# A change to a kernel

A Trainium2 kernel in raw Bass. Each change is traced through the code before it is run; then its result is given, and at the end why.

## The inputs

From the reference program:

~~~python
D_MODEL = 1024
BATCH = 1
SEQ = 512
DEPTH = 2
N_META = 16
N_A_LAYERS = DEPTH // 2
N_B_LAYERS = DEPTH - N_A_LAYERS
NORM_EPS = 1e-6
GDN_QK_HEADS = 8
GDN_V_HEADS = 16
GDN_DK = 128
GDN_DV = 128
GDN_CONV = 4
GDN_CHUNK = 64
GDN_QK_W = GDN_QK_HEADS * GDN_DK
GDN_V_W = GDN_V_HEADS * GDN_DV
GDN_CONV_W = 2 * GDN_QK_W + GDN_V_W
GDN_IN_W = GDN_CONV_W + GDN_V_W + 2 * GDN_V_HEADS
MLA_HEADS = 16
MLA_NOPE = 128
MLA_ROPE = 64
MLA_V = 128
MLA_Q_RANK = 256
MLA_KV_RANK = 128
MLA_QK = MLA_NOPE + MLA_ROPE
MLA_V_W = MLA_HEADS * MLA_V
MLA_IN_W = MLA_Q_RANK + MLA_V_W
ROPE_THETA = 10000.0
Q_BLOCK = 128
DEPTH_2 = 1
CTX_LEN = 256
GRID_W = 64
EPS = 1e-6
MIX_WIDTH = D_MODEL
GLA_WIDTH = MIX_WIDTH // 2
DIFF_WIDTH = MIX_WIDTH - GLA_WIDTH
GLA_HEADS = 4
GLA_DV = GLA_WIDTH // GLA_HEADS
GLA_DK = GLA_DV // 2
GLA_QK = GLA_HEADS * GLA_DK
GLA_GATE_RANK = 16
GLA_GATE_NORM = 16.0
GLA_CHUNK = 64
DIFF_HEADS = 4
DIFF_DV = DIFF_WIDTH // DIFF_HEADS
DIFF_DH = DIFF_DV // 2
def setup_inputs(seed=0):
    out = dict(first_inputs(seed))
    for name, value in second_inputs(seed + 1).items():
        if name != "x":
            out[name + "_2"] = value
    return out
def setup_inputs(seed=0):
    import zlib
    import numpy as np
    out = dict(_drawn_inputs(seed))
    spreads = {}
    factors = {'post_norm': 2.68,
     'gdn_out_norm': 2.867,
     'kv_norm': 4.585,
     'kv_latent_norm': 3.91,
     'mla_q_latent_norm': 8.0,
     'ctx_2': 2.813,
     'b_mod_2': 7.285,
     'norm1_g_2': 8.0,
     'gla_gate_up_2': 3.482,
     'gla_gate_bias_2': 8.0,
     'gla_norm_g_2': 8.0,
     'diff_q_norm_g_2': 8.0,
     'diff_k_norm_g_2': 8.0,
     'diff_lambda_q_2': 64.0,
     'diff_lambda_k_2': 8.0,
     'diff_norm_g_2': 64.0,
     'norm2_g_2': 8.0}
    for name, (base, spread) in spreads.items():
        noise = np.random.default_rng([zlib.crc32(name.encode()), seed]).standard_normal(out[name].shape)
        drawn = base * np.exp(spread * noise) if base else spread * noise
        out[name] = __import__('jax').numpy.asarray(drawn.astype(out[name].dtype))
    for name, factor in factors.items():
        out[name] = (out[name] * factor).astype(out[name].dtype)
    return out
~~~

## The kernel

This version passes the check below. Parts that the changes do not touch are left out, as marked.

~~~python
from contextlib import ExitStack
import concourse.bass as bass
import numpy as np
from concourse import mybir
F32 = mybir.dt.float32
ALU = mybir.AluOpType
ACT = mybir.ActivationFunctionType
AX = mybir.AxisListType
P = 128
D = 1024
KD = D // P
SEQ = 512
# ... lines 13 to 16 left out
NCH = L // C
HC = NCH // 2
EPS = 1e-6
QK_HEADS, V_HEADS = 8, 16
GDN_Z = 4096
GDN_BA = 6144
B16 = 16
B32 = 32
NB16 = -(-C // B16)
MATS = 2 * NCH
# ... lines 27 to 50 left out
def _tables():
# ... lines 52 to 60 left out
    put("level", ((i % B32 >= B16)[:, None] & (j < B16)[None, :]).astype(np.float32))
# ... lines 62 to 117 left out
    VEC_ROWS[_name] = (_at, _n)
    _at += _n
assert _at == P
GDN_SIDES = 189
REUSED = {
    "ms2": ("w_d", 48), "ti": ("ds_d", 40), "lam_mm": ("o_d", 48), "dnms": ("sso", 0),
    "dpv": ("kk", 16),
    "invU": ("act_g", 8), "glog": ("invA", 24), "gktr": ("invB", 24), "gsum": ("xin0", 16), "gsil": ("xin1", 16), "gla_sq": ("xin2", 16), "gla_ms": ("xin3", 16),
    "grow_out": ("const2_in", 16), "go_t": ("sq0_sum", 5), "sq2_d": ("oe_d", 48), "lat_u": ("r2_d", 8), "rs2_d": ("r2_d", 24),
    "xm_d": ("silu", 32), "te": ("r_d", 8), "dnln": ("dt_d", 8),
# ... lines 128 to 134 stand in the diff
    "gla_r": ("ms0", 1), "gcopy": ("rev", 16), "gla_l": ("rr", 9), "lam_d": ("csil_z", 2),
    "ropq_in": ("nrow_in", 112), "tab2_in": ("nrow_in", 128), "row_out": ("const2_in", 112), "mrow_in": ("vec_in", 48), "grow_in": ("const_in", 16), "gfin": ("hn0", 8), "fs_d": ("mx", 64), "sqa_d": ("msq", 17), "fp_d": ("pn", 64), "fv_d": ("pt", 64), "ft_d": ("tr", 64),
    "op_d": ("sc", 64), "ov_d": ("ex", 64), "os_d": ("pj", 88), "ot_d": ("pev", 80), "modt_d": ("dve_g", 2), "prot": ("dve_g", 26), "lrl": ("rstd0", 1), "mo_t": ("sq0_sum", 21),
}
CREDITED = ("og_d", "hid_d", "xo_d", "out_st")
class Chain:
    def __init__(self, eng, sem):
        self.eng, self.sem, self.base, self.n = eng, sem, 0, 0
    def link(self, ins):
        ins.then_inc(self.sem, 1)
        self.n += 1
        self.eng.wait_ge(self.sem, self.base + self.n)
    def enter(self, i, per, start):
        self.base, self.n = i * per + start, 0
    def leave(self, per):
        assert self.n == per, (self.n, per)
def two_blocks(nc, t):
    ctx = ExitStack()
    with ctx:
        def sb(name, n):
            return ctx.enter_context(nc.sbuf_tensor(name, [P, n], F32))
        def sem(name):
            return ctx.enter_context(nc.semaphore(name))
# ... lines 158 to 218 left out
        R = [scr[:, a + k * 2 * L:a + (k + 1) * 2 * L] for k in range(8)]
# ... lines 220 to 228 left out
        TUc = R[6][0:C, 0:2 * MATS * B32].rearrange("p (w n) -> p w n", w=2)
        Tw, Uw = (R[6][0:3 * B32, k * MATS * B32:(k + 1) * MATS * B32] for k in range(2))
        P6 = R[6][2 * B32:C, 0:MATS * 64]
        T64 = res[0:64, 4 * L:4 * L + MATS * 64]
        Pc = R[7][0:C, 0:MATS * B32]
        Kc = R[7][0:3 * B32, MATS * B32:2 * MATS * B32]
        W16 = R[7][0:MATS * NB16, 2 * MATS * B32:2 * MATS * B32 + B16 * B16]
        outer = R[6][0:MATS * NB16, 2 * MATS * B32:2 * MATS * B32 + B16 * B16 // 4]
# ... lines 237 to 256 left out
        ROWS = [slice(0, B32), slice(B32, 2 * B32), slice(2 * B32, C)]
        def blk(ap, m, r, q):
            return ap[r, m * C + q.start:m * C + q.stop]
        def blks(ap, r, q):
            return ap.rearrange("p (m n) -> p m n", m=MATS)[r, :, q]
# ... lines 262 to 266 left out
        FOLDS = (4, QK_HEADS - 1)
        EARLY_ROWS = ("w0a", "w0b", "w1a", "w1b")
        LAST_SIDE = ("z1a", "z1b", "w1a", "w1b")
        def beside(i, l, part):
            nxt = i + 1 < QK_HEADS
# ... lines 272 to 285 left out
        def scan_side(i):
            if i + 1 == QK_HEADS:
# ... lines 288 to 292 left out
        for i_ in range(QK_HEADS):
            for l_ in range(1, 7):
                for part_ in range(2):
                    SIDE += [(x, n_) for x, n_, _, b_ in beside(i_, l_, part_)
                             if b_ == (KD if x in DENSE else EARLY if x in EARLY_ROWS else 1)]
            SIDE += scan_side(i_)
        SIDE += [("mt", FOLDS[1])] + [(x, QK_HEADS - 1) for x in OUT_MEANS]
# ... lines 300 to 304 left out
        for k_, x_ in enumerate(SIDE):
# ... lines 306 to 309 left out
            elif k_ < SMALL0 or x_[0] in DENSE + EARLY_ROWS or x_[0] in OUT_MEANS and x_[1] == QK_HEADS - 1:
# ... lines 311 to 326 left out
                k -= 1
            return SIDE[k] if k >= 0 else None
        def gate_no(name):
            return 2 * int(name[1]) + HAB.index(name[2]) + 1
        def bounded_no(n):
            return 5 + 3 * n
        names = """const_in const2_in vec_in xin0 xin1 xin2 xin3 c_act sq0_done ms0 rstd0 hn0 ba_mm ba_ev gate_gc
            s0 s1 s2 wm_in side_mm side_ev conv silu sq_d r_d gincl_d dperm dsc dtr dnsq
            dmin_d dt_d qk_d kk oss dnr lam_e nprep attn_d gscan invA invB invP invT ks_d t_d w_d vn_d vk_d ds_d
            st_d o_d oe_d sqo_d sso r2_d og_d act_chain dve_chain act_g dve_g go0 go1 go2 go3 gout
            gout_ev go_sq go_acc go_ms go_rstd gres mres act_chain2 dve_chain2 msq mms mrstd mhn md_in md_mm
# ... lines 338 to 344 stand in the diff
            return s[name], n + REUSED.get(name, (None, 0))[1] + (name in CREDITED)
        def credit(eng, names):
            for name in names:
                eng.sem_inc(s[name], 1)
        nrow = nc.dram_tensor("norm_rows", (QK_HEADS, 4, HALF), F32, kind="Internal").ap()
        mrow = nc.dram_tensor("mean_rows", (QK_HEADS, 4, HALF), F32, kind="Internal").ap()
        grow = nc.dram_tensor("gate_rows", (V_HEADS, L), F32, kind="Internal").ap()
        pair16 = nc.dram_tensor("pair_blocks", (MATS, NB16 * B16, B16), F32, kind="Internal").ap()
        inv16 = nc.dram_tensor("inverse_blocks", (MATS, NB16 * B16, B16), F32, kind="Internal").ap()
        w_gdn = t["gdn_w_in"][0].rearrange("(k p) n -> p k n", p=P)
        w_mod = t["w_mod_2"][0].rearrange("(k p) n -> p k n", p=P)
        def wslot(k, n, kt=KD):
            return slot[k][:, 0:kt * n].rearrange("p (k n) -> p k n", k=kt)
        act_link = dve_link = None
        block = ctx.enter_context(nc.Block())
# ... lines 360 to 399 left out
        HALVES = (slice(0, HALF), slice(HALF, L))
        WHOLE = (slice(0, SEQ),)
# ... lines 402 to 448 left out
        def gemm_out_dve(dve, gain, y, h):
# ... lines 450 to 452 left out
            def square_sum(j):
                dve.wait_ge(*up("go_sq", j + 1))
                x = slice(0, L) if j < 4 else HALVES[(j - 4) // 4]
# ... lines 456 to 484 left out
            dve.wait_ge(*up("h_in", 16))
# ... lines 486 to 530 left out
        def meta_blocks(b):
            r = slice(32 * b, 32 * b + 32)
# ... lines 533 to 564 left out
        def z_S(p):
            _, A12, A21, _ = z_w(p)
# ... lines 567 to 595 left out
        TOKEN_HALVES = (slice(0, SEQ // 2), slice(SEQ // 2, SEQ))
        M_UNITS = [(m_, slice(0, SEQ)) for m_ in range(4)] + [(m_, x_) for x_ in TOKEN_HALVES for m_ in range(4, KD)]
# ... lines 598 to 630 left out
        def mla_pe(pe):
# ... lines 632 to 639 left out
            def q_down(k, h):
                x = (slice(N_META, HALF), HALVES[1])[h]
# ... lines 642 to 678 left out
            def piece(h, kind, part=None):
# ... lines 680 to 705 left out
                elif kind[0] == "z":
                    A11, A12, _, A22 = z_w(p)
# ... lines 708 to 717 left out
                elif kind in ("ka", "kb"):
                    x = slice(0, KEYS[1]) if kind == "ka" else slice(KEYS[1], L)
# ... lines 720 to 744 left out
            def score(n, q):
# ... lines 746 to 750 left out
                x = slice(q * P, (q + 1) * P)
# ... lines 752 to 839 left out
            for j in range(2, len(M_UNITS)):
# ... lines 841 to 844 left out
                if j == 6:
                    pe.wait_ge(*up("sqs_d", 1))
# ... lines 847 to 850 left out
                if j == 10:
                    pe.wait_ge(*up("sqs_d", 2))
                    mm(PS[:, 6, CTX:SEQ], const("mean_d"), sq2[:, 0, CTX:SEQ], start=True, stop=True).then_inc(s["ms2"], 1)
                out_rows(j, range(8, 16))
        def mla_act(act):
            A = nc.scalar.activation
            chain = Chain(act, s["act_chain2"])
            link = chain.link
            residual_squares(act, 1)
            act.wait_ge(*up("mms", 1))
            link(A(two(mrs), halves(6), ACT.Ln, bias=eps))
# ... lines 862 to 872 left out
            def piece(h, kind):
# ... lines 874 to 888 left out
                elif kind in ("ka", "kb"):
                    x = slice(0, KEYS[1]) if kind == "ka" else slice(KEYS[1], L)
# ... lines 891 to 961 left out
            def out_scale(h):
                x = TOKEN_HALVES[h]
                act.wait_ge(*up("mo_ms", h + 1))
                link(A(grs[:, x], PS[:, 3, x], ACT.Ln, bias=eps))
                A(grs[:, x], grs[:, x], ACT.Exp, scale=-0.5).then_inc(s["mo_rstd"], 1)
            def in_scale(n):
                x = XM_PARTS[n]
                act.wait_ge(*up("ms2", n + 1))
                link(A(rs2[:, x], PS[:, 6, (0, CTX, 0)[n]:(0, CTX, 0)[n] + CTX], ACT.Ln, bias=eps))
# ... lines 971 to 1003 left out
        def mla_dve(dve):
            V = nc.vector
            chain = Chain(dve, s["dve_chain2"])
            link = chain.link
# ... lines 1008 to 1025 left out
            V.tensor_copy(ckm.rearrange("p (m n) -> p m n", m=4)[:, :, 0:N_META],
                          ckv[:, 0:N_META].rearrange("p (o n) -> p o n", o=1).broadcast_to([P, 4, N_META])).then_inc(s["latn"], 1)
# ... lines 1028 to 1038 left out
            def rotate(p):
                of = piece_no(2 * p, "qr")
                raw, o = PS[:, item_bank(2 * p, "qr"), :], qr_b[p % 2]
                lo, hi = slice(0, 64), slice(64, P)
# ... lines 1043 to 1048 left out
            def maximum(n, q):
# ... lines 1050 to 1052 left out
                link(V.tensor_tensor(dia, dia, const("causal"), ALU.add))
                link(V.tensor_reduce(nm[:, k:k + 1], scores(q), AX.X, ALU.max))
                V.tensor_scalar(nms[:, k:k + 1], nm[:, k:k + 1], -MLA_SCALE, None, ALU.mult).then_inc(s["mx"], 1)
            def normalise(n, q):
                k = 4 * (n % 2) + q
                dve.wait_ge(*up("ex", order_no(n, q)))
                link(V.reciprocal(prec[:, k:k + 1], psum_[:, k:k + 1]))
# ... lines 1060 to 1063 left out
            def gate_weight_sums(p):
# ... lines 1065 to 1067 left out
                link(V.tensor_tensor(S1, A21, A22, ALU.add))
                V.tensor_tensor(S3, A11, A21, ALU.subtract)
                link(V.tensor_tensor(S2, S1, A11, ALU.subtract))
                V.tensor_tensor(S4, A12, S2, ALU.subtract).then_inc(s["zsum_d"], 1)
# ... lines 1072 to 1089 left out
            for n in range(MLA_HEADS):
# ... lines 1091 to 1117 left out
                if n == 0:
                    V.tensor_tensor(z_T[3], z_T[1], x_z[2], ALU.subtract).then_inc(s["zsum_d"], 1)
# ... lines 1120 to 1148 left out
            def squares_sum(n):
# ... lines 1150 to 1153 left out
                V.tensor_tensor(sq2[:, 0, x], sq2[:, 0, x], sq2[:, 1, x], ALU.add).then_inc(s["sqs_d"], 1)
# ... lines 1155 to 1194 left out
            for k in range(KD):
# ... lines 1196 to 1198 left out
                if 2 <= k:
                    dve.wait_ge(*up("sq2_d", KD + k + 1))
                    if k > 2:
                        dve.wait_ge(*up("sqs_d", k))
                    if k < 7:
                        V.tensor_tensor(sq2[:, 0, x], sq2[:, 0, x], sq2[:, k - 1, x], ALU.add).then_inc(s["sqs_d"], 1)
# ... lines 1205 to 1301 left out
        IN_SLOTS = [(1536, 32, "down"), (256, 256, "gk"), (0, 256, "gq"), (2080, 256, "dk"), (512, 256, "gv"),
                    (768, 256, "gv"), (1568, 256, "dq"), (1824, 256, "dq"), (2336, 256, "dk"), (2592, 256, "dv"),
                    (2848, 256, "dv"), (1024, 256, "gr"), (1280, 256, "gr")]
        IN_TILES = []
        seen = {}
        for n_, (_, w_, kind_) in enumerate(IN_SLOTS):
# ... lines 1308 to 1428 left out
        def b2_sp(sp):
            def in_slot(n):
                at, w, _ = IN_SLOTS[n]
# ... lines 1432 to 1466 left out
            for u in range(2, KF):
                sp.wait_ge(*up("fi_mm", f_no(u - 2, 7)))
# ... lines 1469 to 1474 left out
            def store(m):
                sp.wait_ge(*up("xo_d", m + 1))
                sp.dma_start(t["out"][m * P:(m + 1) * P, :], xo[m]).then_inc(s["out_st"], 16)
            for u in range(2):
                sp.wait_ge(*up("fo_mm", 7 * u + 7))
# ... lines 1480 to 1484 left out
            sp.wait_ge(*up("out_st", 16 * KD))
        def b2_pe(pe):
            mm = nc.tensor.matmul
            def in_rows(n, part, ka, kb):
                sl, kind, m, _ = IN_TILES[n]
# ... lines 1490 to 1509 left out
            pe.wait_ge(*up("sqs_d", 7))
# ... lines 1511 to 1515 left out
            def tile(n, ka, kb):
                sl, kind, m, _ = IN_TILES[n]
# ... lines 1518 to 1524 left out
                if ka == 0:
# ... lines 1526 to 1530 left out
                    if n == DKB:
                        pe.wait_ge(*up("snap_d", 10))
# ... lines 1533 to 1591 left out
            def ktr(z, part):
                b = pair("ktr", 2 * z + part)
                pe.wait_ge(*up("kdd_d", z + 1))
# ... lines 1595 to 1598 left out
            def gds(z, n):
# ... lines 1600 to 1604 left out
                if i >= 2:
                    pe.wait_ge(*up("snap_d", i - 1))
# ... lines 1607 to 1612 left out
            def out(h):
                b = pair("out", h)
                if h == 0:
                    pe.wait_ge(*up("gattn", 1))
                    pe.wait_ge(*up("gcopy", 4))
                    pe.wait_ge(*up("snap_d", 10))
# ... lines 1619 to 1634 left out
            def ms(j):
                for n in (2 * j, 2 * j + 1):
                    _, q2, w, _ = tiles8[n]
# ... lines 1638 to 1647 left out
            def perm(j):
                b = pair("perm", j)
                for n in (2 * j, 2 * j + 1):
                    x, _, w, _ = tiles8[n]
# ... lines 1652 to 1727 left out
            def ffn_product(u, j):
# ... lines 1729 to 1759 left out
                ins.then_inc(s["fi_mm"], 1)
# ... lines 1761 to 1764 left out
            def out_product(u, q, a, b):
                for k in range(KH):
                    ins = mm(PS[:, q, 0:QTR], a[:, k, :], b[:, k, :], start=(k == 0), stop=(k == KH - 1))
                ins.then_inc(s["fo_mm"], 1)
# ... lines 1769 to 1797 left out
        def b2_act(act):
            A = nc.scalar.activation
            chain = Chain(act, s["act_chain3"])
            link = chain.link
# ... lines 1802 to 1837 left out
            def kd_a(z):
                act.wait_ge(*up("gde", 2 * z + 1))
# ... lines 1840 to 1875 left out
            def sq(j):
# ... lines 1877 to 1880 left out
                for n in (2 * j, 2 * j + 1):
                    x, q2, _, _ = tiles8[n]
                    act.wait_ge(*up("te", te_no("dq", n) if n < 4 else te_no("dk", n - 4)))
                    A(q2, x, ACT.Square).then_inc(s["dnsq"], 1)
            def ln(j):
                for n in (2 * j, 2 * j + 1):
                    _, q2, w, _ = tiles8[n]
# ... lines 1888 to 1894 left out
                for n in (2 * j, 2 * j + 1):
                    _, q2, _, _ = tiles8[n]
# ... lines 1897 to 1940 left out
            def first_product(u):
                b = u % 2
                act.wait_ge(*up("fi_mm", f_no(u, 1)))
# ... lines 1944 to 1957 left out
            for u in range(KF):
# ... lines 1959 to 1962 left out
                A(f_g[b], f_g[b], ACT.Silu).then_inc(s["sg_d"], 1)
            for u in range(KD // 2):
                act.wait_ge(*up("fo_mm", 7 * u + 1))
# ... lines 1966 to 1968 left out
        def b2_dve(dve):
            V = nc.vector
            chain = Chain(dve, s["dve_chain3"])
            link = chain.link
# ... lines 1973 to 1992 left out
            def kd_a(z):
# ... lines 1994 to 1998 left out
                TT(kdd.rearrange("p k (c n) -> p k c n", n=P), cz[:, :, :, e:e + 1].broadcast_to([P, 2, 6, P]), cz,
                   ALU.subtract).then_inc(s["gde"], 1)
            def kd_b(z):
                dve.wait_ge(*up("gdx", 3 * z + 1))
                TT(kdd, kdd, gk, ALU.mult).then_inc(s["kdd_d"], 1)
                dve.wait_ge(*up("gdx", 3 * z + 3))
                TT(qdec[:, z], qdec[:, z], gq, ALU.mult).then_inc(s["gde"], 1)
# ... lines 2006 to 2010 left out
            def lv_a(n):
# ... lines 2012 to 2019 left out
                TT(E[:, :, :, ki, :], ref, cx[:, :, :, ki, :], ALU.subtract).then_inc(s["gexp_in"], 1)
# ... lines 2021 to 2045 left out
            def gds(z, n):
# ... lines 2047 to 2052 left out
                if n > 0:
                    dve.wait_ge(*up("snap_d", i))
# ... lines 2055 to 2063 left out
                ins.then_inc(s["snap_d"], 1)
# ... lines 2065 to 2074 left out
            def nx(j):
                for n in (2 * j, 2 * j + 1):
                    x, q2, _, g = tiles8[n]
# ... lines 2078 to 2080 left out
            def perm(j):
                for n in (2 * j, 2 * j + 1):
                    x, _, w, _ = tiles8[n]
# ... lines 2084 to 2097 left out
            def mixture(u):
# ... lines 2099 to 2102 left out
                rr = dst[:, 20 + 4 * (u % 2):22 + 4 * (u % 2)]
# ... lines 2104 to 2147 left out
            def weight_sums(u):
# ... lines 2149 to 2154 left out
                TT(S2, S1, G1, ALU.subtract).then_inc(s["fs_d"], 2)
                dve.wait_ge(*up("fs_d", 4 * u + 3))
                TT(S4, G2, S2, ALU.subtract).then_inc(s["fs_d"], 1)
# ... lines 2158 to 2181 left out
            def token_sums(k):
                dve.wait_ge(*up("xm2_d", KD + 2 * k + 2))
                TT(T3[:, k, :], f_x(1, 1)[:, k, :], T1[:, k, :], ALU.subtract).then_inc(s["ft_d"], 1)
# ... lines 2185 to 2192 left out
            TT(T1, T1, f_x(0, 0), ALU.subtract).then_inc(s["ft_d"], 1)
            dve.wait_ge(*up("ft_d", 8))
            TT(T4, f_x(1, 0), T2, ALU.subtract).then_inc(s["ft_d"], 1)
            for u in range(KF):
                b = u % 2
                dve.wait_ge(*up("fp_d", u + 1))
                dve.wait_ge(*up("fi_mm", f_no(u, 2)))
                TT(f_v[b], f_bank(u, 1), f_p1[b], ALU.add).then_inc(s["fv_d"], 1)
                dve.wait_ge(*up("fi_mm", f_no(u, 3)))
                dve.wait_ge(*up("fv_d", 7 * u + 1))
                TT(f_w[b], f_bank(u, 2), f_v[b], ALU.add).then_inc(s["fv_d"], 1)
                dve.wait_ge(*up("fi_mm", f_no(u, 4)))
# ... lines 2205 to 2209 left out
                dve.wait_ge(*up("fi_mm", f_no(u, 5)))
                TT(f_g[b][:, 0:QTR], f_bank(u, 0), f_p1[b], ALU.add).then_inc(s["fv_d"], 1)
                dve.wait_ge(*up("fi_mm", f_no(u, 6)))
                TT(f_g[b][:, QTR:SEQ], f_bank(u, 1), f_w[b], ALU.add).then_inc(s["fv_d"], 1)
                dve.wait_ge(*up("fi_mm", f_no(u, 7)))
# ... lines 2215 to 2217 left out
                dve.wait_ge(*up("sg_d", u + 1))
                TT(hid[:, u, :], f_g[b], f_up[b], ALU.mult).then_inc(s["hid_d"], 1)
                if u >= KH:
# ... lines 2221 to 2224 left out
                    TT(T3, h1, T1, ALU.subtract).then_inc(s["ot_d"], 1)
                    dve.wait_ge(*up("ot_d", n + 1))
                    TT(T1, T1, hid[:, k, 0:QTR], ALU.subtract).then_inc(s["ot_d"], 1)
                    dve.wait_ge(*up("ot_d", n + 2))
                    TT(T2, h1, T1, ALU.subtract).then_inc(s["ot_d"], 1)
                    dve.wait_ge(*up("ot_d", n + 3))
                    TT(T4, h0, T2, ALU.subtract).then_inc(s["ot_d"], 1)
            def out_sums(u, part):
                A11, A12, A21, A22 = o_w_of(u)
                S1, S2, S3, S4 = o_S
                if part == 0:
# ... lines 2236 to 2238 left out
                    TT(S2, S1, A11, ALU.subtract).then_inc(s["os_d"], 1)
                    TT(S3, A11, A21, ALU.subtract).then_inc(s["os_d"], 1)
                else:
                    dve.wait_ge(*up("os_d", 4 * u + 2))
                    TT(S4, A12, S2, ALU.subtract).then_inc(s["os_d"], 1)
            out_sums(0, 0)
            out_sums(0, 1)
            for u in range(KD // 2):
                x0, x1 = xo[2 * u], xo[2 * u + 1]
                def sum_(o, q, x, product, own=None):
                    dve.wait_ge(*up("fo_mm", 7 * u + product))
# ... lines 2250 to 2252 left out
                def finish(m, x, own):
                    dve.wait_ge(*up("ov_d", 7 * u + own))
                    V.scalar_tensor_tensor(out=x, in0=x, scalar=modb[:, MG2 + m, 0:1], in1=hx[:, m, :], op0=ALU.mult,
                                           op1=ALU.add).then_inc(s["xo_d"], 1)
# ... lines 2257 to 2270 left out
        @block.sync
        def _(sp):
            credit(sp, ["out_st"])
            sp.dma_start(CT[:, 0:FIRST_W], t["tables"][:, 0:FIRST_W]).then_inc(s["const_in"], 16)
            for g in range(4):
                x = slice(2 * g * L, 2 * (g + 1) * L)
# ... lines 2277 to 2294 left out
            def blocks(q):
                w = min(B16, C - B16 * q)
                return slice(B16 * q, B16 * q + w), w
            def pairs_out(n):
                sp.wait_ge(*up("nprep", n + 1))
                for q in range(NB16):
                    x, w = blocks(q)
                    sp.dma_start(pair16[:, x, 0:w].rearrange("m j i -> j m i"),
                                 NT[x].rearrange("p (m n) -> p m n", m=MATS)[:, :, x]).then_inc(s["nd_out"], 16)
                sp.wait_ge(*up("nd_out", 16 + 16 * NB16 * (n + 1)))
                sp.dma_start(W16, pair16.rearrange("m (q j) i -> (m q) (j i)", q=NB16)).then_inc(s["nd_in"], 16)
            def inverses_in(n):
                sp.wait_ge(*up("sv_d", n + 1))
                sp.dma_start(inv16.rearrange("m (q j) i -> (m q) (j i)", q=NB16), W16).then_inc(s["nu_out"], 16)
                sp.wait_ge(*up("nu_out", 16 * (n + 1)))
                for q in range(NB16):
                    x, w = blocks(q)
                    at = B16 * (q % 2)
                    sp.dma_start(Kc[x].rearrange("p (m n) -> p m n", m=MATS)[:, :, at:at + w],
                                 inv16[:, x, 0:w].rearrange("m j i -> j m i")).then_inc(s["nu_in"], 16)
# ... lines 2315 to 2326 left out
            sp.wait_ge(*up("csil_z", 2))
            sp.dma_start(pair16.rearrange("m r i -> (m r i)").rearrange("(p n) -> p n", p=NB16 * B16), Kc[:, 0:MATS * B16])\
# ... lines 2329 to 2335 left out
            for i in range(QK_HEADS):
                if i + 1 < QK_HEADS:
# ... lines 2338 to 2348 left out
                if i + 2 < QK_HEADS:
                    used("kb", i + 1)
                    qk_weights(i + 2)
                if i + 1 < QK_HEADS:
# ... lines 2353 to 2356 left out
                if i + 2 < QK_HEADS:
                    used("v1b", i + 1)
                    v_weights(i + 2)
                if i + 2 == QK_HEADS:
# ... lines 2361 to 2364 left out
                if i + 1 < QK_HEADS:
# ... lines 2366 to 2368 left out
            used("m2", QK_HEADS - 1)
            gemm_out_load(sp, 3)
            used("z1b", QK_HEADS - 1)
            gemm_out_load(sp, 2)
            sp.wait_ge(*up("og_d", QK_HEADS))
# ... lines 2374 to 2381 left out
            sp.dma_start(res[:, :], t["h_cols"]).then_inc(s["h_in"], 16)
            mla_sp(sp)
            b2_sp(sp)
        @block.tensor
        def _(pe):
            mm = nc.tensor.matmul
            pe.wait_ge(*up("const_in", 16))
            for _ in range(WARM):
                mm(PS[:, 0, 0:P], const("mean_d"), const("mean_d"), start=True, stop=True)
            for k in (0, 6, 7):
                pe.wait_ge(*(up("sq0_sum", 5) if k == 0 else up("sq0_done", k + 1)))
# ... lines 2393 to 2441 left out
            def natural(name, n):
                b = begin(name, n)
                if name == "v0na":
                    pe.wait_ge(*up("km_d", 2 * n + 2))
# ... lines 2446 to 2484 left out
            def squares(w, n):
                if w == 0:
                    pe.wait_ge(*up("sq_d", n + 1))
                else:
                    pe.wait_ge(*up("rev", 2 * n + 1))
# ... lines 2490 to 2492 left out
                ins.then_inc(s["rr"], 1)
            def square_rows(n):
# ... lines 2495 to 2498 left out
                ins.then_inc(s["rr"], 1)
            def products(w, n):
                if w == 0:
                    pe.wait_ge(*up("qk_d", n + 1))
                else:
                    pe.wait_ge(*up("km_d", 2 * n + 1))
                qk_ = qkb[n % 2]
                for c in range(NCH):
                    x = slice(c * C, (c + 1) * C)
# ... lines 2508 to 2536 left out
            def invert(i):
                U = Ub[i % 2]
                Tc = TUc[:, 0].rearrange("p (m n) -> p m n", m=MATS)
                Uc = TUc[:, 1].rearrange("p (m n) -> p m n", m=MATS)
                Pc_ = Pc.rearrange("p (m n) -> p m n", m=MATS)
                T64_ = T64.rearrange("p (m n) -> p m n", m=MATS)
                P6_ = P6.rearrange("p (m n) -> p m n", m=MATS)
# ... lines 2544 to 2549 left out
                pe.wait_ge(*up("invT", i * 10 + 1))
                for m in range(MATS):
# ... lines 2552 to 2556 left out
                pe.wait_ge(*up("invP", i * 3 + 1))
                for m in range(MATS):
                    x = slice(m * B32, (m + 1) * B32)
# ... lines 2560 to 2565 left out
                pe.wait_ge(*up("invT", i * 10 + 2))
                for m in range(MATS):
# ... lines 2568 to 2573 left out
                pe.wait_ge(*up("invP", i * 3 + 2))
                for m in range(MATS):
                    x = slice(m * B32, (m + 1) * B32)
# ... lines 2577 to 2581 left out
                pe.wait_ge(*up("invT", i * 10 + 8))
                for m in range(MATS):
                    ins = mm(PS[c, m // 6, m % 6 * 64:m % 6 * 64 + 64], blk(NT, m, slice(0, 64), c), T64_[:, m, :],
# ... lines 2585 to 2588 left out
                pe.wait_ge(*up("invP", i * 3 + 3))
                for m in range(MATS):
# ... lines 2591 to 2594 left out
            def scan(i):
# ... lines 2596 to 2601 left out
                pe.wait_ge(*up("invT", i * 10 + 10))
                pe.wait_ge(*up("side_ev", side_no("m2", i)))
                pe.wait_ge(*up("attn_d", i + 1))
                for c in range(NCH):
                    x = slice(c * C, (c + 1) * C)
# ... lines 2607 to 2618 left out
                    if n < QK_HEADS:
# ... lines 2620 to 2636 left out
                    if n < QK_HEADS:
# ... lines 2638 to 2667 left out
            for i in range(QK_HEADS):
# ... lines 2669 to 2671 left out
            for name in OUT_MEANS:
                item(name, QK_HEADS - 1)
            pe.wait_ge(*up("side_ev", side_no("mt", FOLDS[1])))
            pe.wait_ge(*up("oe_d", 6 * QK_HEADS))
            gemm_out_pe(pe, og, HALVES, up("og_d", QK_HEADS - 1), up("og_d", QK_HEADS))
            mla_pe(pe)
            b2_pe(pe)
        @block.scalar
        def _(act):
            nonlocal act_link
            chain = Chain(act, s["act_chain"])
            act_link = chain.link
# ... lines 2684 to 2717 left out
            def raw(name, n):
# ... lines 2719 to 2721 left out
                if n > 0 or c >= 2:
                    act.wait_ge(*up("conv", n * 4 + c - 1))
# ... lines 2724 to 2727 left out
            def silu(c, n):
                act.wait_ge(*up("conv", n * 4 + c + 1))
# ... lines 2730 to 2744 left out
            def decays(n):
                act.wait_ge(*up("grow_in", 16 * n))
                act.wait_ge(*up("egb_d", n))
# ... lines 2748 to 2755 left out
            def norm_log(w, n):
                act.wait_ge(*up("rr", 2 * n + w + 1))
                A(two(lrn[:, w * L:(w + 1) * L]), halves(4), ACT.Ln, bias=(eps128, eps)[w], scale=(float(P), 1.0)[w])\
                    .then_inc(s["rev"], 1)
            def norm_rows(n):
                act.wait_ge(*up("rr", n + 2))
                for w in range(2):
                    x = slice(64 * w, 64 * w + 64)
                    A(lrn[x, 0:HALF], PS[x, 4, 0:HALF], ACT.Ln, bias=(eps128, eps)[w][x], scale=(float(P), 1.0)[w])\
                        .then_inc(s["rev"], 1)
                act.wait_ge(*up("rev", 2 * n + 2))
                A(lrn[:, 0:HALF], lrn[:, 0:HALF], ACT.Exp, scale=-0.5).then_inc(s["r_d"], 1)
            def norm_exp(n):
                act.wait_ge(*up("rev", 2 * n + 2))
                A(lrn, lrn, ACT.Exp, scale=-0.5).then_inc(s["r_d"], 1)
            def early_part(name, n):
                src = ready(name, n)
                act.wait_ge(*up("conv", 4 * QK_HEADS))
                act.wait_ge(*up("silu", 4 * QK_HEADS))
# ... lines 2775 to 2804 left out
            def output(c, i):
# ... lines 2806 to 2809 left out
                x = slice(c * C, (c + 1) * C)
                A(oraw.rearrange("p (h n) -> p h n", h=2)[:, :, x], src, ACT.Copy)
                A(osqs.rearrange("p (h n) -> p h n", h=2)[:, :, x], src, ACT.Square).then_inc(s["oe_d"], 1)
            def invert(i):
                n = i + 1
                nxt = n < QK_HEADS
# ... lines 2816 to 2854 left out
            def scan(i):
                n = i + 1
                if n < QK_HEADS:
# ... lines 2858 to 2890 left out
            act.wait_ge(*up("csil_z", 1))
# ... lines 2892 to 2905 left out
            raw("v1b", 0)
            silu(3, 0)
            for i in range(QK_HEADS):
                invert(i)
                scan(i)
            nc.scalar.preload_act_table_set(LN_EXP)
            mod_cols(FOLDS[1])
            for name in OUT_MEANS:
                out_log(name, QK_HEADS - 1)
            out_rstd(QK_HEADS - 1)
# ... lines 2916 to 2921 stand in the diff
            chain = Chain(dve, s["dve_chain"])
            dve_link = chain.link
            credit(dve, ["og_d", "hid_d", "xo_d"])
            V = nc.vector
            V.memset(csil[:, :], 0.0).then_inc(s["csil_z"], 1)
            for k in range(1, 6):
                dve.wait_ge(*up("sq0_done", k + 1))
                if k > 1:
                    dve.wait_ge(*up("sq0_sum", k - 1))
                V.tensor_tensor(sq0[:, 0, :], sq0[:, 0, :], sq0[:, k, :], ALU.add).then_inc(s["sq0_sum"], 1)
# ... lines 2932 to 2943 left out
            dve_link(ins)
# ... lines 2945 to 2948 left out
            dve_link(V.tensor_tensor(g3[1], ba[:, :, 16:32], dtb.rearrange("p (o h) -> p o h", o=1)
                                     .broadcast_to([C, NCH, 16]), ALU.add))
            dve_link(V.tensor_scalar(gx[2], gx[1], -1.0, None, ALU.mult))
            V.tensor_tensor(gx[2], gx[2], gx[1], ALU.min).then_inc(s["dve_g"], 1)
            dve.wait_ge(*up("act_g", 4))
            dve_link(V.tensor_scalar(gx[0], gx[0], 1.0, None, ALU.add))
            dve_link(V.reciprocal(GV[:, K_BETA * 96:K_BETA * 96 + 96], gx[0]))
            dve_link(V.scalar_tensor_tensor(out=gx[1], in0=gx[1], scalar=0.0, in1=gx[3], op0=ALU.max, op1=ALU.add))
            dve_link(V.tensor_scalar(gx[1], gx[1], -1.0, None, ALU.mult))
            V.tensor_tensor(GVk[:, K_G], g3[1], nega.rearrange("p (o h) -> p o h", o=1).broadcast_to([C, NCH, 16]),
# ... lines 2959 to 2961 left out
            V.tensor_tensor(gx[5], PS[0:C, 1, 0:96], GV[:, 0:96], ALU.subtract).then_inc(s["dve_g"], 1)
            dve.wait_ge(*up("act_g", 7))
            dve_link(V.tensor_tensor(GV[:, K_KD * 96:K_KD * 96 + 96], gx[5], GV[:, K_BETA * 96:K_BETA * 96 + 96],
                                     ALU.mult))
            def convolve(c, n, steps=range(3)):
                tile = (n, n + 8, n * 2 + 16, n * 2 + 17)[c]
                dve.wait_ge(*up("side_ev", side_no(("qb", "kb", "v0b", "v1b")[c], n)))
                for j in steps:
                    ins = V.scalar_tensor_tensor(out=acc[c % 2], in0=pre[c % 2][:, j:j + L], scalar=CONV[:, j, tile:tile + 1],
                                                 in1=acc[c % 2], op0=ALU.mult, op1=ALU.add)
                    if j < 2:
                        dve_link(ins)
                    else:
                        ins.then_inc(s["conv"], 1)
# ... lines 2976 to 2978 left out
            rep = lambda ap: ap.rearrange("p (o n) -> p o n", o=1).broadcast_to([C, 2, L])
            def chunk_gates(n):
                hc = hcb[n % 2]
                ins = V.tensor_copy(hc[:, :, :, :], GVk[:, :, :, 2 * n:2 * n + 2])
                dve_link(ins)
                if n > 0:
                    return
                V.tensor_tensor(gincl.rearrange("p (h c n) -> p h c n", h=2, n=C),
                                const("incl", C).rearrange("p (a b n) -> p a b n", a=1, b=1).broadcast_to([C, 2, NCH, C]),
                                hc[:, K_G].rearrange("p c (h o) -> p h c o", o=1).broadcast_to([C, 2, NCH, C]),
                                ALU.mult).then_inc(s["gincl_d"], 1)
            def exponent(name, n):
# ... lines 2991 to 2993 left out
                V.tensor_tensor(DT[:, at:at + HALF].rearrange("p (c n) -> p c n", n=C),
                                PS[0:C, side_bank(name, n), 0:HALF].rearrange("p (c n) -> p c n", n=C),
                                hcb[n % 2][:, K_GC, HC * b:HC * b + HC, h:h + 1].broadcast_to([C, HC, C]), ALU.subtract)\
                    .then_inc(s["dmin_d"], 1)
            def exponents(n, h):
                dve.wait_ge(*up("grow_in", 16 * n))
                V.tensor_tensor(DT[:, h * L:(h + 1) * L].rearrange("p (c n) -> p c n", n=C),
                                gcrow[0:C, h * L:(h + 1) * L].rearrange("p (c n) -> p c n", n=C),
                                hcb[n % 2][:, K_GC, :, h:h + 1].broadcast_to([C, NCH, C]), ALU.subtract)\
# ... lines 3003 to 3012 left out
            def pair_mask(w, n):
                dve.wait_ge(*up("kk", 2 * n + w + 1))
                dve.wait_ge(*up("dt_d", n + 1))
                V.tensor_tensor(b3((kkm, kqm)[w]), PS[0:C, 4:6, 0:HALF].rearrange("p b (c n) -> p b c n", n=C),
                                const(("strict", "incl")[w], C).rearrange("p (a b n) -> p a b n", a=1, b=1)
                                .broadcast_to([C, 2, HC, C]), ALU.mult).then_inc(s["km_d"], 1)
            def pair_matrix(n):
                dve.wait_ge(*up("dt_d", n + 1))
                dve.wait_ge(*up("km_d", 2 * n + 1))
                dve_link(V.tensor_tensor(h2(NT), h2(DT), rep(kkm), ALU.mult))
                n4 = NT.rearrange("p (h c n) -> p h c n", h=2, n=C)
                V.tensor_tensor(n4, n4, hcb[n % 2][:, K_BETA].rearrange("p c (h o) -> p h c o", o=1)
# ... lines 3025 to 3042 stand in the diff
                V.transpose(Tw, Uw).then_inc(s["invT"], 1)
            def pairs(n):
                dve.wait_ge(*up("invA", n * 3 + 1))
                V.tensor_tensor(c12(Pc), c12(PS[0:C, 0, 0:MATS * B32]), const("level", C).rearrange("p (o n) -> p o n", o=1)
                                .broadcast_to([C, MATS, B32]), ALU.mult).then_inc(s["invP"], 1)
            def output_decays(n, h):
                if h == 0:
                    dve_link(V.tensor_copy(gl, egbn.rearrange("p h (c n) -> p (h c) n", n=C)[:, :, C - 1]))
                ins = V.tensor_tensor(egb[:, h, :], egbn[:, h, :], qkb[n % 2][:, 0, :], ALU.mult)
                if h == 1:
                    ins.then_inc(s["egb_d"], 1)
            def attention_decays(n):
                dve.wait_ge(*up("km_d", 2 * n + 2))
# ... lines 3056 to 3058 left out
            def out_scale(n):
                if n + 1 < QK_HEADS:
# ... lines 3061 to 3063 left out
                dve_link(V.scalar_tensor_tensor(out=oraw, in0=oraw, scalar=col("gdnout"), in1=r2, op0=ALU.mult,
# ... lines 3065 to 3068 left out
            def mod_part(n, j):
                dve.wait_ge(*up("side_ev", side_no("m%d" % j, n)))
                dve_link(V.transpose(modblk, modev[j]))
                if n >= 5:
                    dve.wait_ge(*up("side_mm", side_no("mt", FOLDS[0])))
                V.tensor_copy(modsum[:, n % 5].rearrange("p m q v -> p (m q) v")[:, 8 * j:8 * j + 8],
                              modblk.rearrange("p (b n) -> p b n", n=B32)[:, :, 0:2]).then_inc(s["modt_d"], 1)
            def invert(i):
                n = i + 1
                nxt = n < QK_HEADS
                U = Ub[i % 2]
                attention_decays(i)
                output_decays(i, 0)
                output_decays(i, 1)
# ... lines 3083 to 3089 stand in the diff
                    exponents(n, 0)
                start_inverse(i)
                pairs(i)
                dve.wait_ge(*up("invB", i * 3 + 1))
                V.tensor_tensor(TUc[:, 0], TUc[:, 0], PS[0:C, 1, 0:MATS * B32], ALU.subtract).then_inc(s["invT"], 1)
                dve.wait_ge(*up("invT", i * 10 + 2))
                V.transpose(Uw, Tw).then_inc(s["invU"], 1)
                a, b, c = ROWS
                def diagonal(w, r):
                    k = r.stop - r.start
                    o = T64.rearrange("p (m n) -> p m n", m=MATS)[r, :, r] if w == 0 else blks(U, r, r)
                    V.tensor_copy(o, c12(TUc[:, w])[r, :, 0:k]).then_inc(s["invT"], 1)
# ... lines 3102 to 3105 left out
                V.tensor_scalar(Pc[b, :], PS[b, 0, 0:MATS * B32], -1.0, None, ALU.mult).then_inc(s["invP"], 1)
# ... lines 3107 to 3109 left out
                V.tensor_copy(T64.rearrange("p (m n) -> p m n", m=MATS)[b, :, a], c12(PS[b, 3, 0:MATS * B32]))\
                    .then_inc(s["invT"], 1)
                V.tensor_copy(blks(U, a, b), c12(PS[a, 4, 0:MATS * B32])).then_inc(s["invT"], 1)
# ... lines 3113 to 3117 left out
                V.tensor_scalar(P6.rearrange("p (b n) -> p b n", b=2), PS[c, 0:2, 0:MATS * B32], -1.0, None, ALU.mult)\
                    .then_inc(s["invP"], 1)
# ... lines 3120 to 3123 left out
                V.tensor_copy(blks(U, slice(0, 64), c), PS[0:64, 2, 0:MATS * 24].rearrange("p (m n) -> p m n", m=MATS))\
                    .then_inc(s["invT"], 1)
            def scan(i):
                n = i + 1
                nxt = n < QK_HEADS
                hc = hcb[i % 2]
                for c in range(NCH):
# ... lines 3131 to 3139 left out
                    for o, kind, done in ((vkb, K_KD, "vk_d"), (vnb[c % 2], K_BETA, "vn_d")):
                        if kind == K_KD and c == NCH - 1:
                            continue
                        V.tensor_tensor(h2(o), h2(PS[0:C, 0, 256:512]),
                                        hc[:, kind, c, :].rearrange("p (h o) -> p h o", o=1).broadcast_to([C, 2, P]),
                                        ALU.mult).then_inc(s[done], 1)
                    if c < NCH - 1:
# ... lines 3147 to 3149 left out
                        else:
                            dve.wait_ge(*up("st_d", i * 5 + c))
                            for h in range(2):
                                x = slice(h * P, (h + 1) * P)
# ... lines 3154 to 3181 left out
            V.memset(Kc, 0.0).then_inc(s["csil_z"], 1)
# ... lines 3183 to 3188 left out
            for i in range(QK_HEADS):
                invert(i)
                scan(i)
            out_scale(QK_HEADS - 1)
            out_gate(QK_HEADS - 1)
# ... lines 3194 to 3198 left out
def kernel(**inputs):
# ... lines 3200 to 3221 left out
    assert [n for n, _ in vec] == list(VEC_ROWS)
    arrays["vecs"] = _np.ascontiguousarray(_np.concatenate(
        [rows(a["gdn_conv_w"][0])] + [x for _, x in vec] + [rows(a["gla_gate_bias_2"][0])], axis=1))
# ... lines 3225 to 3227 left out
    arrays["gate_vecs"] = _np.ascontiguousarray(_np.broadcast_to(both, (C, 32)))
# ... lines 3229 to 3233 left out
~~~

## The check

Each version is built for the chip and then run in the instruction-level simulator with its race detector on. The run must end, and the outputs must be finite and agree with the reference within bounds. A version can fail by a data race, a semaphore race, a deadlock, NaN or inf, wrong values, a read of memory that it has not written, or a refusal by the build. The simulator fills memory that was never written with NaN and refuses most reads of bytes that still belong to an earlier tile. The race detector takes semaphore waits and drains, with what follows from them, as order. Queue order serves between TensorE's matmuls and transposes, except in the row-tile case below; on another engine it does not order a compute instruction's write after an earlier compute instruction's read, whatever the distance. It also counts as data races, when nothing orders them, two engines on one PSUM bank and 32-partition quadrant, reads included; two matmuls from different row tiles of one tiling mode into one bank and quadrant; and two Pool instructions in which different Q7 cores both read or both write the same 16 partitions, the cores being counted from each operand's start partition. A wait on an engine's compute instruction covers its earlier compute instructions. Most reads of SBUF or PSUM bytes last written under another tensor's name are refused, padding included.

## Change 1, to the kernel above

~~~diff
--- before.py
+++ after.py
@@ -128,7 +128,7 @@
     "dex": ("side_ev", GDN_SIDES), "gzero": ("t_d", 40), "mt_d": ("vn_d", 48),
     "lam_s": ("vk_d", 40), "zsum_d": ("st_d", 40), "dnx": ("st_d", 48), "zmix_d": ("sqo_d", 0), "drope": ("sqo_d", 7), "dmx": ("sq_d", 8), "da": ("gincl_d", 1),
     "osq": ("dmin_d", 26), "oss_d": ("qk_d", 8), "dmerge": ("nprep", 8), "gabs": ("attn_d", 8),
- "gde": ("invP", 24), "kdd_d": ("invT", 80), "fo0": ("nd_in", 128), "fo1": ("nu_out", 128), "fi_mm": ("egb_d", 8), "fi0": ("nu_in", 768), "fi1": ("sv_d", 8), "snap_d": ("conv", 32),
+ "gde": ("invP", 24), "kdd_d": ("invT", 80), "fo0": ("nd_in", 128), "fo1": ("nu_out", 128), "fi_mm": ("egb_d", 8), "fi0": ("nu_in", 768), "fi1": ("sv_d", 8), "fo_mm": ("gp_chain", 224), "snap_d": ("conv", 32),
     "mo0": ("go0", 32), "mo1": ("go1", 32), "mo2": ("go2", 32), "mo3": ("go3", 32), "mout": ("gout", 12),
     "mout_ev": ("gout_ev", 10), "mo_sq": ("go_sq", 12), "mo_acc": ("go_acc", 12), "mo_ms": ("go_ms", 2),
     "mo_rstd": ("go_rstd", 2), "gla_o": ("sq0_done", 8),
@@ -338,7 +338,7 @@
             ptm_d krt krf krr lat latsq lms lrs latn mh0 mh1 pj pev ex sc mx pn pt tr pv ogm nd_out act_chain3 dve_chain3
             cx_in ii0 ii1 ii2 ii3 small_in nrow_in dat doe osr glog_e gln gdx knat2_d gds gexp_in gexp gqk
             gpair gmask gattn mix_d wo_in0 wo_in1 wo_mm x1_d sq3_d ms3 rs3_d mt3_d xm2_d nu_in sv_d egb_d hid_d
-            sg_d nd_in nu_out fo_mm xo_d out_st sq0_sum csil_z rev rr km_d h_in sqs_d""".split()
+            sg_d nd_in nu_out gp_chain xo_d out_st sq0_sum csil_z rev rr km_d h_in sqs_d""".split()
         s = {n: sem(n) for n in names}
         s.update({n: s[old] for n, (old, _) in REUSED.items()})
         def up(name, n):
@@ -2916,6 +2916,24 @@
             gemm_out_act(act, yT)
             mla_act(act)
             b2_act(act)
+        @block.gpsimd
+        def _(gp):
+            gp_link = Chain(gp, s["gp_chain"]).link
+            G = nc.gpsimd
+            def block_inverses(n):
+                gp.wait_ge(*up("nd_in", 16 * (n + 1)))
+                w = W16.rearrange("p (j i) -> p j i", i=B16)
+                for k in range(B16 - 2, 0, -1):
+                    x, y, size = slice(0, k), slice(k + 1, B16), B16 - 1 - k
+                    o = outer[:, 0:k * size].rearrange("p (j i) -> p j i", i=size)
+                    gp_link(G.tensor_tensor(o, w[:, x, k:k + 1].broadcast_to([MATS * NB16, k, size]),
+                                             w[:, k:k + 1, y].broadcast_to([MATS * NB16, k, size]), ALU.mult))
+                    ins = G.tensor_tensor(w[:, x, y], w[:, x, y], o, ALU.subtract)
+                    if k > 1:
+                        gp_link(ins)
+                ins.then_inc(s["sv_d"], 1)
+            for i in range(QK_HEADS):
+                block_inverses(i)
         @block.vector
         def _(dve):
             nonlocal dve_link
@@ -3025,18 +3043,6 @@
                                 .broadcast_to([C, 2, NCH, C]), ALU.mult).then_inc(s["nprep"], 1)
             ident32 = const("ident32", C).rearrange("p (o n) -> p o n", o=1).broadcast_to([C, MATS, B32])
             c12 = lambda ap: ap.rearrange("p (m n) -> p m n", n=B32)
-            def block_inverses(n):
-                dve.wait_ge(*up("nd_in", 16 * (n + 1)))
-                w = W16.rearrange("p (j i) -> p j i", i=B16)
-                for k in range(B16 - 2, 0, -1):
-                    x, y, size = slice(0, k), slice(k + 1, B16), B16 - 1 - k
-                    o = outer[:, 0:k * size].rearrange("p (j i) -> p j i", i=size)
-                    dve_link(V.tensor_tensor(o, w[:, x, k:k + 1].broadcast_to([MATS * NB16, k, size]),
-                                             w[:, k:k + 1, y].broadcast_to([MATS * NB16, k, size]), ALU.mult))
-                    ins = V.tensor_tensor(w[:, x, y], w[:, x, y], o, ALU.subtract)
-                    if k > 1:
-                        dve_link(ins)
-                ins.then_inc(s["sv_d"], 1)
             def start_inverse(n):
                 dve.wait_ge(*up("nu_in", 16 * NB16 * (n + 1)))
                 dve_link(V.tensor_tensor(c12(TUc[:, 1]), ident32, c12(Kc[0:C]), ALU.subtract))
@@ -3083,7 +3089,6 @@
                 if nxt:
                     dve.wait_ge(*up("attn_d", i + 1))
                     chunk_gates(n)
-                block_inverses(i)
                 mod_part(i, 0)
                 if nxt:
                     convolve(0, n)
~~~

### Trace

1. The diff, hunk by hunk.
- REUSED: `fo_mm` becomes an alias of a new semaphore `gp_chain` with offset 224. It was a semaphore of its own.
- `names`: `fo_mm` leaves the list and `gp_chain` takes its place.
- New `@block.gpsimd`: `block_inverses(n)` for n = 0..7, working on `W16` (R[7]) and `outer` (R[6]). It waits on `nd_in` and increments `gp_chain` and `sv_d`.
- DVE: the definition of `block_inverses`, with its `dve_link` calls, is removed.
- DVE `invert(i)`: the call `block_inverses(i)` is removed.

2. Shapes of the Pool operands. SEQ plus 16 meta tokens gives L = 528. With C = 88, as `P6`'s rows 64..C and the 24-wide third block imply, NCH = 6, HC = 3, MATS = 12 and NB16 = ceil(88/16) = 6. So MATS·NB16 = 72 partitions, starting at 0. `W16` is R[7] columns 768..1023 and `outer` is R[6] columns 768..831. The largest k·size is at k = 7, size 8 (or k = 8, size 7), which is 56 elements, within the 64 of `outer`. At k = 14: x = 0..13, y = 15..15, size 1. At k = 1: x = 0..0, y = 2..15, size 14. Every slice is inside 16 by 16.

3. Is the operation legal on Pool? All operands are fp32 SBUF views and none is in PSUM. The Trainium skill's GPSIMD page bars PSUM, and describes `TENSOR_TENSOR` as an ordinary Pool operation. Broadcast operands only set a step to 0 in a free dimension. Both inputs start at partition 0. This closes.

4. Order inside the Pool stream. Product k is linked, so `self.eng.wait_ge(self.sem, self.base + self.n)` follows it before the subtract reads `outer`. The subtract is linked for k > 1, so the next product sees the updated `w` and may overwrite `outer`. The last subtract (k = 1) goes to `sv_d` without a wait on Pool. Could block n+1's first product overwrite `outer` while that subtract still reads it? Pool first waits `nd_in` at 16(n+2). SP issues that DMA into `W16`, and `inverses_in(n)` has `sp.wait_ge(*up("sv_d", n + 1))` before it stores. The SP calls that interleave `inverses_in` and `pairs_out` are left out, so their relative order is not printed. The DMA overwrites `W16` itself and so needs the same order in both versions.

5. Hand-off of the results. `sv_d` at n+1 releases the SP store, then `nu_out`, then the loads into `Kc` that raise `nu_in`. DVE's `start_inverse(n)` waits `nu_in` at 16·6·(n+1). So DVE needs no direct wait on Pool for the data. The chain `nprep` → `nd_in` → Pool → `sv_d` → `nu_in` → DVE has no edge back from DVE's `start_inverse(i)` into Pool's block i. No cycle arises here.

6. Can Pool run earlier than DVE used to, and collide on R[6]? The named views of R[6] printed here are `TUc`, `Tw` and `Uw` in columns 0..767, `P6` in columns 0..767, and `outer` from 768. `outer` is disjoint from the others. Other views of the scratch region, lines 220 to 228 and 237 to 256, are left out, so an overlap with a scan buffer cannot be settled from the printed code.

7. DVE with the block gone. The `dve_link` calls removed raised `dve_chain` 27 times per head. `Chain.n` counts at build time, so the remaining links renumber themselves with base 0. No REUSED entry names `dve_chain` as its old semaphore, so no offset depends on the lost 216 increments. `sv_d` still gets one increment per head: 8, which matches `"fi1": ("sv_d", 8)`. `nd_in` gets 16 per head: 128, which matches `"fo0"`.

8. Neighbours of the removed call. In `invert(i)` the next DVE work is `mod_part(i, 0)`, which has its own `side_ev` wait. `chunk_gates(n)` ends in `dve_link(ins)` and for n > 0 returns. Nothing printed there leaned on the removed `nd_in` wait.

9. Now the alias. `up("fo_mm", n)` gives (`gp_chain`, n + 224), since `fo_mm` is not in CREDITED. Does Pool leave `gp_chain` at 224? `range(B16 - 2, 0, -1)` is 14, 13, ..., 1, which is 14 trips.
- k = 14: the product is linked (+1) and the subtract is linked (+1), value 2.
- k = 8: the seventh trip ends at 14.
- k = 2: the thirteenth trip ends at 26.
- k = 1: the product is linked, value 27. `if k > 1` is false, so the subtract only raises `sv_d`.
One block adds 27. Eight blocks add 216, not 224. The offset 224 equals 8·28, as if the last subtract were linked too.

10. Does something else add the missing 8? `gp_chain` is a new name, so no line outside the diff can increment it by that name. The printed `credit` calls name `out_st`, `og_d`, `hid_d` and `xo_d`. All REUSED entries are printed, and only `fo_mm` points to `gp_chain`. The remaining increments are those made under the name `fo_mm` by PE.

11. Increments from PE. `out_product` ends with `ins.then_inc(s["fo_mm"], 1)`. The waits index it as 7·u + product with u in `range(KD // 2)`, which is 4 units of 7 products: 28. The highest value `gp_chain` can reach is 216 + 28 = 244.

12. Waits on it. ACT has, for u = 0..3, `act.wait_ge(*up("fo_mm", 7 * u + 1))`: targets 225, 232, 239, 246. The last is above 244. SP waits `7 * u + 7` for u = 0, 1: 231 and 238, reached only after products 15 and 22 instead of 7 and 14. DVE waits `7 * u + product`, up to 252. ACT's wait at 246 cannot be met even if PE issues all 28 products without pause.

13. It can stall sooner. SP's wait for 231 holds back whatever SP does after it, and ACT sees product 1 only once product 9 has finished. If PE waits for evacuation or weights in the omitted lines, it stops earlier. The exact point is not visible, but the end is the same. The late waits are stricter than intended, so they let no reader run ahead and create no race.

14. Weighing. The residual concern is an unseen overlap of `outer` with a scan buffer in R[6], which would be a data race met earlier; no printed line shows it. The certain fault, on every schedule, is the count: 216 Pool links against an offset of 224, leaving waits of 246 and more against a semaphore that ends at 244 at most. ACT and DVE never finish the output projection, and SP never gets its full `out_st` count. The forecast is a hang.

Verdict before the run: it deadlocks (chance of passing: 3 in 100).

### Result

The version deadlocked.

~~~text
DeadlockException: Deadlock detected!
simulate(): machine quiescent with 41 timeline(s) still parked — deadlock:
  Core 0: ACT waits for PE, PE waits for ACT.
  Core 0: ACT is stuck at I-11415 (Activation, kernel.py:1968): gp_chain (Sem243) is 2
~~~

## Trying a fix

Steps 9 to 12 found this: 27 links a block leave `gp_chain` at 216, against an offset of 224. The message shows ACT parked on `gp_chain`, with PE and ACT waiting for each other; its cut value adds nothing. The offset must be 216.

~~~diff
--- before.py
+++ after.py
@@ -129,5 +129,5 @@
     "lam_s": ("vk_d", 40), "zsum_d": ("st_d", 40), "dnx": ("st_d", 48), "zmix_d": ("sqo_d", 0), "drope": ("sqo_d", 7), "dmx": ("sq_d", 8), "da": ("gincl_d", 1),
     "osq": ("dmin_d", 26), "oss_d": ("qk_d", 8), "dmerge": ("nprep", 8), "gabs": ("attn_d", 8),
- "gde": ("invP", 24), "kdd_d": ("invT", 80), "fo0": ("nd_in", 128), "fo1": ("nu_out", 128), "fi_mm": ("egb_d", 8), "fi0": ("nu_in", 768), "fi1": ("sv_d", 8), "fo_mm": ("gp_chain", 224), "snap_d": ("conv", 32),
+ "gde": ("invP", 24), "kdd_d": ("invT", 80), "fo0": ("nd_in", 128), "fo1": ("nu_out", 128), "fi_mm": ("egb_d", 8), "fi0": ("nu_in", 768), "fi1": ("sv_d", 8), "fo_mm": ("gp_chain", 216), "snap_d": ("conv", 32),
     "mo0": ("go0", 32), "mo1": ("go1", 32), "mo2": ("go2", 32), "mo3": ("go3", 32), "mout": ("gout", 12),
     "mout_ev": ("gout_ev", 10), "mo_sq": ("go_sq", 12), "mo_acc": ("go_acc", 12), "mo_ms": ("go_ms", 2),
~~~

With 216, every `fo_mm` wait counts Pool's 8·27 links and then PE's products, up to 216 + 28 = 244, so ACT, DVE and SP are released in step. Pool has finished long before PE first raises the semaphore, since `sv_d` feeds each head. The remaining risk is a race at the exact counts, or an overlap in left-out lines; the run reached the output projection without one, so it weighs little. Chance of passing: 90 in 100.

The patched version passed the check.

The run confirms that 216 is the total that Pool leaves on `gp_chain`: every `fo_mm` wait is met and no fault that the hang had hidden appears, though the patched version was not run on a chip. The patch cures the fault; it adds no wait and gives up neither the move to Pool nor the reuse of the semaphore. The printed code shows no other offset to mend.

## Why change 1 failed

The deciding rule is the code's own: `up` adds the offset of `REUSED` to the count asked for, so a wait counts the new name's increments alone only if the offset equals the total that the semaphore's earlier users leave. Before the change `fo_mm` had its own semaphore and offset 0, so its waits did not depend on how many links `block_inverses` makes. A chip would hang as well, since the Trainium skill's "Debugging Trainium Hangs" names unsatisfiable semaphore waits as a cause.

The trace in hindsight. The forecast of a hang was right, and steps 9, 11 and 12 decided it. The message has PE and ACT waiting on each other, which fits the earlier stall that step 13 allowed for; its exact place rests on left-out PE lines and on a value that is cut. The patched version, with only the offset changed, settles the doubts of steps 4 and 6 for the simulator: neither the reuse of `outer` and `W16` nor an unseen overlap in R[6] is reported there. It also bears out the Pool operands of step 3 and the order in step 5.

To carry over. When a semaphore is reused with an offset, count every increment that its earlier users make on it, leaving out an instruction that signals another semaphore instead, such as the last one of a linked chain, and compare the total with the offset.
